# A change to a kernel

A Trainium2 kernel in raw Bass. Each change is traced through the code before it is run; then its result is given, and at the end why.

## The inputs

From the reference program:

~~~python
D_MODEL = 1024
BATCH = 1
SEQ = 256
DEPTH = 2
DEC_BATCH = 8
DEC_SEQ = 8
PAST_LEN = 2048
PAGE_SIZE = 128
HEAD_DIM = 128
DN_HEADS = 4
MOBA_HEADS = 4
DN_WIDTH = DN_HEADS * HEAD_DIM
MOBA_WIDTH = MOBA_HEADS * HEAD_DIM
MIX_WIDTH = DN_WIDTH + MOBA_WIDTH
DN_CONV = 4
DN_CHUNK = 64
MOBA_BLOCK = 256
MOBA_TOPK = 3
MOBA_QCHUNK = 32
SC_CONV = 3
FFN_CONV = 3
D_FF = 2816
N_ATT_LAYERS = (DEPTH + 1) // 2
N_CONV_LAYERS = DEPTH // 2
OFF_DN_QKV = 0
OFF_DN_Z = 3 * DN_WIDTH
OFF_DN_BETA = OFF_DN_Z + DN_WIDTH
OFF_DN_A = OFF_DN_BETA + DN_HEADS
OFF_MB_QKV = OFF_DN_A + DN_HEADS
IN_MIX_WIDTH = OFF_MB_QKV + 3 * MOBA_WIDTH
DEEPNORM_ALPHA = (2.0 * DEPTH) ** 0.25
DEEPNORM_BETA = (8.0 * DEPTH) ** -0.25
LN_EPS = 1e-5
NORM_EPS = 1e-6
NEG_INF = -1e30
kernel_name = "hybrid_gdn_moba_shortconv_step"
~~~

The reference program's inputs, by name, type and shape:

~~~text
x_prompt: float32 [1, 256, 1024]
x_sample: float32 [8, 8, 1024]
cache_k: float32 [1, 160, 128, 4, 128]
cache_v: float32 [1, 160, 128, 4, 128]
state_dn: float32 [1, 8, 4, 128, 128]
state_dn_conv: float32 [1, 8, 3, 1536]
state_sc_conv: float32 [1, 8, 2, 1024]
state_ffn_conv: float32 [2, 8, 2, 2816]
page_table: int32 [8, 16]
w_in_mix: float32 [1, 1024, 3592]
dn_conv_w: float32 [1, 4, 1536]
dn_a_log: float32 [1, 4]
dn_dt_bias: float32 [1, 4]
dn_norm_w: float32 [1, 128]
w_out_mix: float32 [1, 1024, 1024]
w_in_sc: float32 [1, 1024, 3072]
sc_conv_w: float32 [1, 3, 1024]
w_out_sc: float32 [1, 1024, 1024]
ln_mix_g: float32 [2, 1024]
ln_mix_b: float32 [2, 1024]
w_up: float32 [2, 1024, 5632]
ffn_conv_w: float32 [2, 3, 2816]
w_down: float32 [2, 2816, 1024]
ln_ffn_g: float32 [2, 1024]
ln_ffn_b: float32 [2, 1024]
~~~

## The kernel

This version passes the check below. Parts that the changes do not touch are left out, as marked.

~~~python
from contextlib import ExitStack
import concourse.bass as bass
from concourse import mybir
F32 = mybir.dt.float32
F32R = mybir.dt.float32r
I32 = mybir.dt.int32
ALU = mybir.AluOpType
ACT = mybir.ActivationFunctionType
AX = mybir.AxisListType
P = 128
D = 1024
KD = D // P
SEQ, NB, NT = 256, 8, 8
SMP = NB * NT
TOK = SEQ + SMP
H, HD = 4, 128
# ... lines 17 to 44 left out
PA_DN, PA_SC, PA_LMG, PA_LMB, PA_NW, PA_N = 0, 48, 72, 88, 104, 105
# ... lines 46 to 51 left out
v_hi v_lo v_mm o_row o_mm o_hi o_lo
# ... lines 53 to 59 left out
    def up(self, ins, name):
        self.made.append(name)
        assert self.names[len(self.made) - 1] == name, (name, len(self.made))
        ins.then_inc(self.sem, 1)
    def wait(self, eng, name):
        eng.wait_ge(self.sem, self.value[name])
# ... lines 66 to 70 left out
invu16 vn0 vn2 o0 st0 o2 ks1 stS0 vn1 stS1 o1 st1 stS2 stS3 oss0 oss1 oss2 oss3 kvT0 kvT1 kvT2 ps0 ps1 kvT3 kvT4 kvT5
pT0 pT1 pT2 po0 po1 f0_hist mean0 stat0 f0_tail0 f0_tail1 f0_tail2 f0_tail3 f0_tail4 f0_tail5 mean1 stat1
sc_hist sc_tail0 sc_tail1 f1_hist mean2 stat2 f1_tail0 f1_tail1 f1_tail2 f1_tail3 f1_tail4 f1_tail5 mean3 stat3 yT0
yT1 yT2 yT3 yT4 yT5
""".split(),
    "act": """
# ... lines 77 to 84 stand in the diff
msq3 lnv3 rstd3 ln3_0 ln3_1 ln3_2 ln3_3 ln3_4 ln3_5 ln3_6 ln3_7 y1 y3 y5
""".split(),
    "dve": """
gz xl0 xres0 xl1 xres1 xl2 xres2 xl3 xres3 xl4 xres4 xl5 xres5 xl6 xl7 xres6 xres7 ba gxa gx gone beta gsp g ug2
# ... lines 89 to 95 stand in the diff
r2_0 r2_1 r2_2 r2_3 r2_4 r2_5 r2_6 r2_7 mean2 vara2 var2 centred2
t2_2_0 t2_2_1 t2_2_2 xl2_0 t2_2_3 xl2_1 t2_2_4 xl2_2 t2_2_5 t2_2_6 xl2_4 t2_2_7 xl2_5 xl2_7 r3_0 r3_1 r3_2 r3_3 r3_4 r3_5 r3_6 r3_7 mean3 vara3 var3 centred3
t2_3_0 t2_3_1 t2_3_2 t2_3_3 t2_3_4 t2_3_5 t2_3_6 t2_3_7 y0 y2 y4
""".split(),
    "pool": """
# ... lines 101 to 115 left out
def trunk_program(nc, a, o):
    ctx = ExitStack()
    with ctx:
# ... lines 119 to 121 left out
        bank = [ctx.enter_context(nc.psum_tensor(f"bank{i}", [P, 512], F32)) for i in range(8)]
        raw = sb("raw", [P, 2 * KD * 512])
        hi = sb("hi", [P, 2, KD, 256], F32R)
        lo = sb("lo", [P, 2, KD, 256], F32R)
        xh = sb("xh", [P, KD, TOK], F32R)
        xl = sb("xl", [P, KD, TOK], F32R)
        xres = sb("xres", [P, KD, TOK])
        par = sb("par", [P, 3, P])
        ident = sb("ident", [P, P])
# ... lines 131 to 154 left out
        zsb = sb("zsb", [P, H, TOK], stack=s1)
# ... lines 156 to 178 left out
        qg = sb("qg", [P, H, TOK], stack=s2)
# ... lines 180 to 186 left out
        vring = sb("vring", [P, 4, 2, 512], stack=s3)
# ... lines 188 to 205 left out
        voh = sb("voh", [SMP, 512], F32R, stack=s3)
        vol = sb("vol", [SMP, 512], F32R, stack=s3)
# ... lines 208 to 225 left out
        PE, AC, DV, PO = step["pe"], step["act"], step["dve"], step["pool"]
# ... lines 227 to 257 left out
        oT = qk3[:, 0:4, 0:TOK]
# ... lines 259 to 264 left out
        def vec(pack, row):
            return par[:, pack, row:row + 1]
        par2 = par[:, :, :].rearrange("p a c -> p (a c)")
        l2n = sc0[:, 0:8 * LD].rearrange("p (c w) -> p c w", w=LD)
# ... lines 269 to 281 stand in the diff
        ALL, VALL = NB * UNITS, NB * VUNITS
        VALUES = {8: (1, 0), 10: (1, 1), 12: (1, 2), 14: (1, 3), 0: (2, 4), 2: (2, 5), 4: (2, 6), 5: (2, 7)}
        ROUND_V = {3: (1, 0), 5: (1, 1), 8: (1, 2), 10: (1, 3), 12: (1, 4), 14: (1, 5), 0: (2, 6), 2: (2, 7)}
        LAST_V = VALL - VUNITS
# ... lines 286 to 312 left out
        def _(sp_):
# ... lines 314 to 317 left out
            def slot_free(n):
                sp_.wait_ge(s["lo_done"], 2 * (n - 1))
                sp_.wait_ge(s["raw_in"], 32 * n)
            def load_whole(n, src, nk=KD):
                sp_.dma_start(weight(n)[:, 0:nk, :], src).then_inc(s["raw_in"], 32)
            sp_.dma_start(ptab[:, :], a["page_table"].rearrange("(a b) n -> a (b n)", a=1)).then_inc(s["pt_in"], 16)
            for landed, x in (("xleft_in", slice(0, 512)), ("xtok_in", slice(512, D))):
                sp_.dma_start(xtok[:, 0:2, x], a["x_prompt"][0].rearrange("(t p) d -> p t d", p=P)[:, :, x])\
                    .then_inc(s[landed], 16)
                sp_.dma_start(xtok[0:SMP, 2, x], a["x_sample"].rearrange("b t d -> (b t) d")[:, x]).then_inc(s[landed], 16)
            sp_.dma_start(weight(0)[:, :, 0:256], w_mix[:, :, 0:256]).then_inc(s["first_in"], 16)
            sp_.dma_start(weight(0)[:, :, 256:512], w_mix[:, :, 256:512]).then_inc(s["raw_in"], 32)
            for n in range(1, SLOT_MIX):
                if n == 1:
                    sp_.wait_ge(s["raw_in"], 32)
                if n > 1:
                    slot_free(n)
                c0 = 512 * n if n < 4 else 2056 + 512 * (n - 4)
                load_whole(n, w_mix[:, :, c0:c0 + 512])
            slot_free(S_OUT)
            load_whole(S_OUT, w_out[:, :, 0:512])
            sp_.wait_ge(s["pt_in"], 16)
            listed = {}
            def load_list(n):
                _, x = nc.values_load_multi_w_load_instructions(ptab[0:1, 4 * n:4 * n + 4], engines=[sp_.engine], min_val=0,
# ... lines 343 to 345 left out
            def load_pair(out, cache, landed, n):
                for u in range(2):
                    x = listed[2 * n + u]
                    sp_.dma_start(out[:, u, :], cache[bass.ds(x, 1)].rearrange("o p h d -> (o p) (h d)")).then_inc(s[landed], 16)
            for n in range(4 * NB + V_LAG // 2):
                if n < 4 * NB:
                    load_list(n)
                if n == 0:
                    PE.wait(sp_, "o1")
                    DV.wait(sp_, "qg1")
                if n == 1:
                    PE.wait(sp_, "stS2")
                if n == 2:
                    sp_.wait_ge(s["stores"], 16 * 7)
                if n < 4 * NB:
                    after(sp_, "kT_mm", 4 * (n - KS) + 4)
# ... lines 362 to 368 stand in the diff
                        after(sp_, "v_lo", m - VS + 1)
                        load_pair(vpages[m % VS], a["cache_v"][0], f"v_in{m % VS}", m)
                        listed.pop(2 * m), listed.pop(2 * m + 1)
            sp_.wait_ge(s["stores"], 16 * 11)
            sp_.wait_ge(s["kT_mm"], ALL)
            sp_.wait_ge(s["v_lo"], VALL - 4)
            slot_free(S_OUT + 1)
            load_whole(S_OUT + 1, w_out[:, :, 512:1024])
            def feed_forward(layer):
                w_up = a["w_up"][layer].rearrange("(k p) c -> p k c", p=P)
                w_dn = a["w_down"][layer].rearrange("(k p) c -> p k c", p=P)
                with sp_.Fori(0, SLOT_FFN) as i:
                    slot_free(i + S_UP[layer])
                    w = weight(i + S_UP[layer])
                    sp_.dma_start(w[:, :, 0:256], w_up[:, :, bass.ds(i * 256, 256)]).then_inc(s["raw_in"], 16)
                    sp_.dma_start(w[:, :, 256:512], w_up[:, :, bass.ds(i * 256 + DFF, 256)]).then_inc(s["raw_in"], 16)
                with sp_.Fori(0, 2) as i:
# ... lines 386 to 391 left out
            with sp_.Fori(0, 4) as i:
                slot_free(i + S_SC)
                w = weight(i + S_SC)
                sp_.dma_start(w[:, :, 0:256], w_sc[:, :, bass.ds(i * 256 + D, 256)]).then_inc(s["raw_in"], 16)
                sp_.dma_start(w[:, :, 256:512], w_sc[:, :, bass.ds(i * 256 + 2 * D, 256)]).then_inc(s["raw_in"], 16)
            with sp_.Fori(0, 2) as i:
                slot_free(i + (S_SC + 4))
                load_whole(i + (S_SC + 4), w_sc[:, :, bass.ds(i * 512, 512)])
            with sp_.Fori(0, SLOT_OUT) as i:
# ... lines 401 to 403 left out
            for i in range(6):
                half, tile = divmod(i, 3)
                x = slice(512 * half, 512 * half + 512)
                (AC if i % 2 else DV).wait(sp_, f"y{i}")
                y = o["y_p"][0, P * tile:P * tile + P, x] if tile < 2 else o["y_s"].rearrange("b t d -> (b t) d")[:, x]
                sp_.dma_start(y, hraw_y(tile)[:, x]).then_inc(s["y_out"], 16)
            sp_.wait_ge(s["y_out"], 16 * 6)
        @block.gpsimd
        def _(pool):
# ... lines 413 to 420 left out
            link(pool.memset(ident[:], 0.0))
            select(ident[:], [[-1, P]], 0, 1, 1.0, ALU.not_equal)
            PO.up(pool.memset(ones[:], 1.0), "ident_done")
            PAR = [(a["dn_conv_w"].rearrange("l k (c p) -> (l k c) p", p=P), 0, PA_DN, 48),
# ... lines 425 to 427 left out
                   (a["dn_norm_w"], 0, PA_NW, 1),
# ... lines 429 to 520 left out
            def queries_lo(b):
                pool.wait_ge(s["q_hi"], b + 1)
                pool.tensor_tensor(query_rows(b, 96), query_fp(b), query_rows(b, 32), ALU.subtract).then_inc(s["q_lo"], 1)
            DV.wait(pool, "rowc")
# ... lines 525 to 531 left out
            for n in range(LAST_V):
                pool.wait_ge(s["v_hi"], n + 1)
                pool.tensor_tensor(vls[n % 3], vpages[n % VS], vhs[n % 3], ALU.subtract).then_inc(s["v_lo"], 1)
# ... lines 535 to 557 left out
            def normed_lo(n, pack, row):
# ... lines 559 to 566 left out
                for m in range(KD):
                    if m not in POOL_X:
                        DV.wait(pool, f"xl{n}_{m}")
# ... lines 570 to 612 left out
        def _(act):
            def copy(out, in_):
                return act.activation(out, in_, ACT.Copy)
            def split_hi(n, p, landed="raw_in", count=32):
                act.wait_ge(s[landed], 32 * n + count)
                act.wait_ge(s["chunk_done"], 4 * n + (2 * p - 2 + CREDIT))
                copy(hi[:, p], weight(n)[:, :, 256 * p:256 * p + 256]).then_inc(s["hi_done"], 1)
# ... lines 620 to 652 left out
            mix_slot(3, lambda j: act.activation(zsb[:, j, :], bank[j][:, 0:TOK], ACT.Silu).then_inc(s["rel_act"], 1))
# ... lines 654 to 661 left out
            def to_heads(i):
                return lambda j: copy(mbh[:, 4 * i + j, :], bank[j][:, 0:TOK]).then_inc(s["rel_act"], 1)
# ... lines 664 to 695 left out
            for place_, t in enumerate(ORDER):
# ... lines 697 to 700 left out
                AC.up(act.activation(gate(EGC, t, n), gate(GC, t, n), ACT.Exp), f"egc{t}")
                act.activation(gate(KD_, t, n), gate(KD_, t, n), ACT.Exp)
                if t < 2:
                    act.activation(gate(EGL, t), gate(GL, t), ACT.Exp)
                else:
                    act.activation(eglS[:, :], small[:, 8:40], ACT.Exp)
# ... lines 707 to 709 left out
                if t:
                    AC.up(act.activation(t4(vnew[:, 0:H * n]), gcb[:, 0:H * n].rearrange("p (h c) -> p h c", h=H),
                                         ACT.Exp), f"egcb{t}")
                act.activation(dsc[0][0:n, 0:H * n], dsc[0][0:n, 0:H * n], ACT.Exp)
                AC.up(act.activation(dsc[1][0:n, 0:H * n], dsc[1][0:n, 0:H * n], ACT.Exp, scale=-1.0), f"decay{t}")
# ... lines 715 to 718 left out
                if t == LAST:
                    PE.wait(act, "ksT")
                    for u in range(2):
                        ins = copy(kq[:, 256 * u:256 * u + 256].rearrange("p (a t) -> p a t", t=NT),
                                   bank[7][:, :].rearrange("p (a u t) -> p a u t", u=2, t=NT)[:, :, u, :])
                    AC.up(ins, "ksTsb")
            for n, (l, t) in enumerate(INV):
                sz = TILES[t][1]
                if l == 0:
                    continue
                PE.wait(act, f"invw{n}")
                AC.up(copy(wsb[t][0:sz, 0:H * sz], bank[(0, 3, 6)[t]][0:sz, 0:H * sz]), f"wsb{n}")
            PE.wait(act, "vn0")
            AC.up(copy(vnew[:, :], bank[0][:, :]), "vnsb0")
            PE.wait(act, "vn2")
            AC.up(copy(vnewS, bank[7][0:SMP, :]), "vnsb2")
            PE.wait(act, "o0")
            AC.up(copy(oT[:, :, 0:128], t4(bank[1][:, :])), "oT0")
            PE.wait(act, "st0")
            PE.wait(act, "vn1")
            AC.up(copy(vnew[:, :], bank[0][:, :]), "vnsb1")
            PE.wait(act, "o1")
            AC.up(copy(oT[:, :, 128:256], t4(bank[1][:, :])), "oT1")
            for h in range(H):
                DV.wait(act, "oT2")
                AC.wait(act, "oT1")
                AC.up(act.activation(qg[:, h, :], oT[:, h, :], ACT.Square), f"osq{h}")
            def o_logs(hs):
                for h in hs:
                    PE.wait(act, f"oss{h}")
                    AC.up(act.activation(qg[:, h, :], bank[6 + h % 2][:, 0:TOK], ACT.Ln, scale=1.0 / HD, bias=eps6[:, 0:1]),
                          f"oln{h}")
            def kv_rows(cs):
                for i in cs:
                    n = TILES[i % 3][1]
# ... lines 754 to 783 stand in the diff
                    AC.wait(act, "kvtok5")
                    AC.up(copy(voh[:, :], kvtok[0:SMP, 1, 2, :]), "voh")
            def kT_hi(n):
                act.wait_ge(s["kT_mm"], n + 1)
                after(act, "s_mm", n - 2)
                copy(kTh[:, n % 3, :], bank[n % 3][:, :]).then_inc(s["kT_hi"], 1)
            def queries(b):
                act.wait_ge(s["q_fp"], b + 1)
                copy(query_rows(b, 32), query_fp(b)).then_inc(s["q_hi"], 1)
            def v_hi(n):
# ... lines 794 to 797 left out
                copy(vhs[n % 3], vpages[n % VS]).then_inc(s["v_hi"], 1)
            def exponentials(c):
                act.wait_ge(s["shifted"], c + 1)
                after(act, "pT_mm", c)
                act.activation(prob[0:32, 512:576], sbias[0:32, c % 2, 512:576], ACT.Exp, bias=shift[0:32, 2:3],
                               accum_out=dn[0:32, 2:3])
                for i in range(2):
                    x = slice(BLK * i, BLK * i + BLK)
                    ins = act.activation(prob[:, x], sbias[:, c % 2, x], ACT.Exp, bias=shift[:, i:i + 1],
                                         accum_out=dn[:, i:i + 1])
                ins.then_inc(s["p_exp"], 1)
            def turned(c):
                act.wait_ge(s["pT_mm"], c + 1)
                after(act, "v_mm", VUNITS * c)
                copy(pTs[:, 0:NPG, 0, :], bank[6][:, :].rearrange("p (j r) -> p j r", r=32))
                copy(pTs[0:SMP, NPG, 0, :], pTown_b).then_inc(s["pT_hi"], 1)
            def out_rows(d):
# ... lines 815 to 817 left out
                act.activation(orow[:, :], bank[5][0:SMP, :], ACT.Identity, scale=rinv[:, 2 * (d % 2) + 1:2 * (d % 2) + 2])\
                   .then_inc(s["o_row"], 1)
            def out_hi(d):
                act.wait_ge(s["o_mm"], d + 1)
                copy(xh[:, 4:8, SEQ + NT * d:SEQ + NT * d + NT], bank[6][:, 0:32].rearrange("p (h t) -> p h t", h=H))\
                    .then_inc(s["o_hi"], 1)
            o_logs((0, 1))
            queries(0)
            queries(1)
            kT_hi(0)
            kT_hi(1)
            for b in range(NB + 2):
# ... lines 830 to 837 stand in the diff
                        out_rows(b - 2)
                    if u == 7 and 1 <= b <= NB:
                        turned(b - 1)
                    if u in ROUND_V and 0 <= b - ROUND_V[u][0] < NB:
# ... lines 842 to 846 left out
            act.wait_ge(s["v_mm"], VALL)
# ... lines 848 to 853 left out
            def norm(n, gpack, grow, bpack, brow, following):
# ... lines 855 to 860 left out
                AC.up(act.activation(lnt[:, 3, :], lnt[:, 3, :], ACT.Exp, scale=-0.5), f"rstd{n}")
                for m in range(KD):
# ... lines 863 to 865 left out
                    out, name = (xh, f"lnh{n}_{m}") if n < 3 else (xres, f"ln{n}_{m}")
                    AC.up(act.activation(out[:, m, :], xres[:, m, :], ACT.Identity, bias=vec(bpack, brow + m)), name)
            cb3 = cb[:, :].rearrange("p (c w) -> p c w", w=WF)
            def history(name, n):
                PE.wait(act, f"{name}_hist")
                PO.wait(act, f"{name}_zero")
                AC.up(copy(cb3[:, 0:n, 258:338].rearrange("p c (b s) -> p c b s", s=10)[:, :, :, 0:2],
                           bank[6][:, 0:16 * n].rearrange("p (c b k) -> p c b k", c=n, b=NB)), f"{name}_hist")
            def tails(name, n, groups):
                for g in groups:
                    w = min(512, P * n - 512 * g)
                    PE.wait(act, f"{name}_tail{g}")
                    AC.up(copy(rows[0:18, 512 * g:512 * g + w], bank[TAIL_BANK[g % 3]][0:18, 0:w]), f"{name}_tail{g}")
            def feed_forward(layer):
                base = S_UP[layer]
                act.preload_act_table(ACT.Gelu)
                with act.Fori(0, SLOT_FFN) as i:
                    for j in (0, 1):
                        chunk(i + base, j)
                        copy(cb[:, bass.ds((2 * i + j) * WF + 2, SEQ)], bank[j][:, 0:SEQ])
                        copy(cb[:, bass.ds((2 * i + j) * WF + 258, 80)].rearrange("p (b s) -> p b s", s=10)[:, :, 2:10],
# ... lines 887 to 892 left out
                    for j in (0, 1):
                        act.wait_ge(s["h_done"], 2 * i + (KF * layer + j + 3))
                        copy(hh[:, bass.ds(2 * i + j, 1), :], hraw[:, j:j + 1, :]).then_inc(s["hh_done"], 1)
# ... lines 896 to 929 left out
            with act.Fori(0, 4) as i:
                n = i + S_SC
                for j in (0, 1):
                    chunk(n, j)
                    act.wait_ge(s["sc_prod"], 2 * i + (j + 1))
                    copy(hraw[:, j, :], bank[j][:, 0:TOK]).then_inc(s["rel_act"], 1)
# ... lines 936 to 955 left out
        def _(dve):
# ... lines 957 to 962 left out
            def tt(out, a_, b_, op):
                return dve.tensor_tensor(out, a_, b_, op)
# ... lines 965 to 969 left out
            for k in range(KD):
                if k == 6:
                    split_lo(0, 0)
                AC.wait(dve, f"xh{k}")
# ... lines 974 to 1051 left out
            for place_, t in enumerate(ORDER):
# ... lines 1053 to 1082 left out
                if t == 1:
                    AC.wait(dve, "egcb1")
                    DV.up(tt(qg[:, :, 128:256], qk3[:, 0:4, 128:256], t4(vnew[:, :]), ALU.mult), "qg1")
# ... lines 1086 to 1093 left out
            for n, (l, t) in enumerate(INV):
                sz = TILES[t][1]
                w, u, v = ((0, 1, 2), (3, 4, 5), (6, 7, 7))[t]
                if l == 0:
                    PE.wait(dve, f"invw{n}")
                    PO.wait(dve, f"lm{n}")
                    tt(t4(TT[t]), mid(ident[0:sz, 0:sz], H), t4(bank[w][0:sz, 0:H * sz]), ALU.subtract)
                    DV.up(tt(t4(T_[t]), mid(ident[0:sz, 0:sz], H), t4(lmb[n % 2][0:sz, 0:H * sz]), ALU.subtract), f"inv{n}")
                else:
                    PE.wait(dve, f"invu{n}")
                    off = 256 if t == 2 else 0
                    if l < (6, 6, 2)[t]:
                        tt(T_[t], T_[t], bank[u][0:sz, 0:H * sz], ALU.subtract)
                    DV.up(tt(TT[t], TT[t], bank[v][0:sz, off:off + H * sz], ALU.subtract), f"inv{n}")
# ... lines 1108 to 1139 left out
            DV.up(tt(oT[:, :, SEQ:TOK].rearrange("p h (b t) -> p h b t", t=NT),
# ... lines 1141 to 1151 left out
            def prompt(u):
                if u == 0:
                    DV.wait(dve, "spread")
                    DV.wait(dve, "oT2")
# ... lines 1156 to 1196 stand in the diff
                                 xh[:, 4:8, 128 * t:128 * t + 128], ALU.subtract), f"pol{t}")
                    AC.wait(dve, "voh")
                    DV.up(tt(vol[:, :], kvtok[0:SMP, 1, 2, :], voh[:, :], ALU.subtract), "vol")
            dve.memset(qp[:, :, :].bitcast(F32), 0.0)
            DV.up(dve.memset(qpf[:, :, :], 0.0), "rowc0")
            dve.memset(dn[:, :], 0.0)
            for i in range(2):
                tt(fold[:, 32 * i:32 * i + 32], ident[:, 0:32], ident[:, 32:64], ALU.add)
            DV.up(tt(prob[:, 0:32], ident[:, 64:96], ident[:, 96:128], ALU.add), "foldb")
            DV.wait(dve, "foldb")
            for i in range(2):
                ins = tt(fold[:, 32 * i:32 * i + 32], fold[:, 32 * i:32 * i + 32], prob[:, 0:32], ALU.add)
            DV.up(ins, "rowc")
            DV.wait(dve, "rowc")
# ... lines 1211 to 1215 left out
            def kT_lo(n):
                dve.wait_ge(s["kT_hi"], n + 1)
                tt(kTl[:, n % 3, :], bank[n % 3][:, :], kTh[:, n % 3, :], ALU.subtract).then_inc(s["kT_lo"], 1)
            def bias(b, pr):
                dve.wait_ge(s["s_mm"], b * UNITS + (8 * pr + 8))
                after(dve, "p_exp", b - 1)
                q = slice(64 * pr, 64 * pr + 64)
                dve.scalar_tensor_tensor(out=sbias[q, b % 2, 0:512], in0=bank[3 + pr][0:64, :], scalar=SCALE,
                                         in1=keyb[q, :], op0=ALU.mult, op1=ALU.add).then_inc(s["bias_hi"], 1)
            def bias_lo(b, pr):
# ... lines 1226 to 1228 left out
                q = slice(64 * pr, 64 * pr + 64)
# ... lines 1230 to 1260 left out
            def shifts(c):
# ... lines 1262 to 1267 left out
                for g in range(4):
                    tt(shift[32 * g:32 * g + 32, 0:2], pen_b[:, 2 * g:2 * g + 2], r1[:, 0:1].to_broadcast([32, 2]), ALU.subtract)
                dve.tensor_scalar(shift[0:32, 2:3], r1[:, 0:1], -1.0, None, ALU.mult).then_inc(s["shifted"], 1)
            def turned(c):
                dve.wait_ge(s["pT_hi"], c + 1)
                tt(pTs[:, 0:NPG, 1, :], bank[6][:, :].rearrange("p (j r) -> p j r", r=32), pTs[:, 0:NPG, 0, :], ALU.subtract)
                tt(pTs[0:SMP, NPG, 1, :], pTown_b, pTs[0:SMP, NPG, 0, :], ALU.subtract).then_inc(s["pT_lo"], 1)
# ... lines 1275 to 1279 left out
            def out_lo(d):
                dve.wait_ge(s["o_hi"], d + 1)
                x = slice(SEQ + NT * d, SEQ + NT * d + NT)
                tt(xl[:, 4:8, x], bank[6][:, 0:32].rearrange("p (h t) -> p h t", h=H), xh[:, 4:8, x], ALU.subtract)\
                    .then_inc(s["o_lo"], 1)
            def v_lo(n):
                dve.wait_ge(s["v_hi"], n + 1)
                tt(vls[n % 3], vpages[n % VS], vhs[n % 3], ALU.subtract).then_inc(s["v_lo"], 1)
            kT_lo(0)
            kT_lo(1)
            for b in range(NB + 2):
# ... lines 1291 to 1298 stand in the diff
                            bias_lo(b - 1, 1)
                        if u == 1:
                            maxima(b - 1)
                        if u == 2:
# ... lines 1303 to 1320 left out
                    if u in ROUND_V:
                        n = (b - ROUND_V[u][0]) * VUNITS + ROUND_V[u][1]
                        if LAST_V <= n < VALL:
                            if n == LAST_V:
                                dve.wait_ge(s["v_lo"], LAST_V)
                            v_lo(n)
# ... lines 1327 to 1333 left out
            def norm(n, gpack, grow, bpack, brow, following):
                def centre(m):
                    return tt(xres[:, m, :], xres[:, m, :], lnt[:, 4, :], ALU.subtract)
                def scaled(m):
                    if m >= KD - 2:
                        PO.wait(dve, f"centred{n}_{m}")
                    DV.up(dve.scalar_tensor_tensor(out=xres[:, m, :], in0=xres[:, m, :], scalar=vec(gpack, grow + m),
                                                   in1=lnt[:, 3, :], op0=ALU.mult, op1=ALU.mult), f"t2_{n}_{m}")
                def rest(m):
                    if n < 3 and m not in POOL_X:
                        DV.wait(dve, f"t2_{n}_{m}")
                        AC.wait(dve, f"lnh{n}_{m}")
                        DV.up(dve.scalar_tensor_tensor(out=xl[:, m, :], in0=xres[:, m, :], scalar=vec(bpack, brow + m),
                                                       in1=xh[:, m, :], op0=ALU.add, op1=ALU.subtract), f"xl{n}_{m}")
# ... lines 1348 to 1353 left out
                DV.up(tt(lnt[:, 3, :], bank[5][:, 0:TOK], lnt[:, 2, :], ALU.subtract), f"vara{n}")
# ... lines 1355 to 1478 left out
        def _(pe):
# ... lines 1480 to 1520 left out
            def mix_slot(i, **kw):
                project(i, xh, xl, KD, lambda j: pe.wait_ge(s["rel_act"], 4 * i + (j + 1)), lambda k: DV.wait(pe, f"xl{k}"), **kw)
# ... lines 1523 to 1592 left out
            def second_panel(k0, nk):
                project(6, xh, xl, nk, lambda j: pe.wait_ge(s["rel_act"], 24 + (j + 1)), nothing, k0, k0 == 0, k0 + nk == KD,
# ... lines 1595 to 1653 left out
            def outputs(t):
                AC.wait(pe, f"vnsb{t}")
                for h in range(H):
                    q = slice(P * h, P * h + P)
                    ins = mm(bank[1][:, q], vnew[:, q], IN[t][:, q], True, t == 0)
                    if t:
                        ins = mm(bank[1][:, q], spr[:, q], qg[:, h, P:2 * P], False, True)
                PE.up(ins, f"o{t}")
                for h in range(H):
                    q = slice(P * h, P * h + P)
# ... lines 1664 to 1686 left out
            for h in range(H):
                q = slice(P * h, P * h + P)
# ... lines 1689 to 1698 left out
            def o_sums(hs):
                for h in hs:
# ... lines 1701 to 1704 left out
                    PE.up(mm(bank[6 + h % 2][:, 0:TOK], ones[:, :], qg[:, h, :]), f"oss{h}")
            o_sums((0, 1))
            def kv_rows(cs):
                for i in cs:
                    at, n = TILES[i % 3]
                    for h in range(H):
                        ins = pe.transpose(bank[5 + i % 3][0:n, P * h:P * h + P], mbh[:, 4 + 4 * (i // 3) + h, at:at + n],
                                           ident[:, :])
                    PE.up(ins, f"kvT{i}")
            def prompt(stage):
                if stage == "sums":
                    o_sums((2, 3))
                if stage == "kv0":
                    AC.wait(pe, "oln3")
                    kv_rows(range(3))
                if stage == "scores":
                    AC.wait(pe, "kvtok2")
                    for h in range(H):
                        ins = mm(bank[5][:, P * h:P * h + P], mbh[:, h, 0:P], mbh[:, 4 + h, 0:P])
                    PE.up(ins, "ps0")
                    for h in range(H):
                        ins = mm(bank[6 + h // 2][:, 256 * (h % 2):256 * (h % 2) + 256], mbh[:, h, P:2 * P],
                                 mbh[:, 4 + h, 0:2 * P])
                    PE.up(ins, "ps1")
# ... lines 1729 to 1740 stand in the diff
                    for t in range(2):
                        for h in range(H):
                            for c in range(t + 1):
                                ins = mm(bank[5 + t][:, P * h:P * h + P], kvtok[:, 1, c, P * h:P * h + P],
                                         pT[:, 512 * (t + c) + P * h:512 * (t + c) + P * h + P], c == 0, c == t)
                        PE.up(ins, f"po{t}")
            AC.wait(pe, "vnsb1")
            AC.wait(pe, "oT1")
            DV.wait(pe, "rowc")
            def transpose(n):
                g, h = divmod(n, H)
                if h == 0:
                    pe.wait_ge(s[f"k_in{g % KS}"], 64 * (g // KS + 1))
                after(pe, "kT_lo", n - 2)
                for j in range(4):
                    ins = pe.transpose(bank[n % 3][:, P * j:P * j + P], kpages[g % KS][:, j, P * h:P * h + P], ident[:, :])
                ins.then_inc(s["kT_mm"], 1)
            def score(n):
                x, g, h = n // UNITS % 2, n // H, n % H
                pe.wait_ge(s["q_lo"], n // UNITS + 1)
# ... lines 1761 to 1778 left out
            def turn(c):
# ... lines 1780 to 1782 left out
                for j in range(4):
                    pe.transpose(bank[6][:, P * j:P * j + P], prob[:, P * j:P * j + P], ident[:, :])
                pe.transpose(pTown_b, prob[0:32, 512:576], ident[0:32, 0:32])
                mm(den_b, fold[:, :], dn[:, :]).then_inc(s["pT_mm"], 1)
            def values(n):
                d, w = divmod(n, VUNITS)
# ... lines 1789 to 1791 left out
                pe.wait_ge(s["v_lo"], n + 1)
# ... lines 1793 to 1797 left out
                if w == VUNITS - 1:
                    mm(bank[5][0:32, :], pTs[0:SMP, NPG, 0, :], vol[:, :], False, False)
                    ins = mm(bank[5][0:64, :], pTs[0:SMP, NPG, :, :].rearrange("p u r -> p (u r)"), voh[:, :], False, True)
# ... lines 1801 to 1810 left out
            for b in range(NB + 2):
                for u in range(UNITS):
                    n = b * UNITS + u
                    if n < ALL and u % 2 == 0:
                        for x in (n + 2, n + 3):
                            if x < ALL:
# ... lines 1817 to 1824 stand in the diff
                        values((b - VALUES[u][0]) * VUNITS + VALUES[u][1])
                    if u == 6 and 1 <= b <= NB:
                        if b == 1:
                            DV.wait(pe, "pol1")
                        turn(b - 1)
# ... lines 1830 to 1835 stand in the diff
            def stats(n):
                def mean(x, start, stop):
                    return mm(bank[4][:, 0:TOK], onesD[:, :], x, start, stop)
                def square(x, start, stop):
# ... lines 1840 to 1852 left out
            def normed_ready(n, k):
                if k in POOL_X:
                    PO.wait(pe, f"x{n}_{k}")
                else:
                    DV.wait(pe, f"xl{n}_{k}")
            hist_loads = [1]
            def history(name, n):
                hist_loads[0] += 1
                pe.wait_ge(s["hist_in"], 16 * hist_loads[0])
                for c in range(n):
                    ins = pe.transpose(bank[6][:, 16 * c:16 * c + 16], rows[32:48, P * c:P * c + P], ident[32:48, 32:48])
                PE.up(ins, f"{name}_hist")
            def tails(name, n, groups):
                PO.wait(pe, f"{name}_last")
                for g in groups:
                    if g >= 3:
                        AC.wait(pe, f"{name}_tail{g - 3}")
                    for c in range(4 * g, min(n, 4 * g + 4)):
                        ins = pe.transpose(bank[TAIL_BANK[g % 3]][0:18, P * (c % 4):P * (c % 4) + P],
                                           last2[:, 18 * c:18 * c + 18], ident[:, :])
                    PE.up(ins, f"{name}_tail{g}")
            def feed_forward(layer, n):
                base = S_UP[layer]
                with pe.Fori(0, SLOT_FFN) as i:
# ... lines 1877 to 1881 left out
                    project(i + base, xh, xl, KD, free, lambda k: normed_ready(n - 1, k))
# ... lines 1883 to 1901 left out
            project(S_OUT, xh, xl, 4, nothing, nothing, 4, False, True, (0,), 4)
            project(S_OUT, xh, xl, KD, nothing, nothing, panels=(1,))
            history("f0", KF)
            project(S_OUT + 1, xh, xl, KD, lambda j: DV.wait(pe, f"r0_{j}"), nothing)
# ... lines 1906 to 1954 left out
~~~

## The check

Each version is built for the chip and then run in the instruction-level simulator with its race detector on. The run must end, and the outputs must be finite and agree with the reference within bounds. A version can fail by a data race, a semaphore race, a deadlock, NaN or inf, wrong values, a read of memory that it has not written, or a refusal by the build. The simulator fills memory that was never written with NaN and refuses most reads of bytes that still belong to an earlier tile.

## Change 1, to the kernel above

~~~diff
--- before.py
+++ after.py
@@ -77,8 +77,8 @@
 xh0 xh1 xh2 xh3 xh4 xh5 xh6 xh7 par0 par1 par2 hist silu gexp dntail0 dntail1 dntail2 gln l2sq0 l2sq1 l2sq2 l2sq3
 l2sq4 l2sq5 l2sq6 l2sq7 ssln0 ssln1 ssln2 ssln3 rn0 ssln4 ssln5 ssln6 ssln7 rn1 egc2 egcb2 decay2 egc0 decay0
 egc1 egcb1 decay1 ksTsb wsb3 wsb4 wsb5 wsb6 wsb7 wsb8 wsb9 wsb10 wsb11 wsb12 wsb13 wsb14 wsb15 wsb16 vnsb0 vnsb2 oT0
-vnsb1 oT1 osq0 osq1 osq2 osq3 oln0 oln1 oln2 oln3 orn mixh_done kvtok0 kvtok1 kvtok2 kvtok3 kvtok4 kvtok5 pexp0 pexp1
-pexp2 pexp3 pexp4 pexp5 pexp6 pexp7 pTsb0 pTsb1 pTsb2 poh0 poh1 voh sq0_0 sq0_1 sq0_2 sq0_3 sq0_4 sq0_5
+vnsb1 oT1 osq0 osq1 osq2 osq3 oln0 oln1 oln2 oln3 orn0 orn1 kvtok0 kvtok1
+mixh0 kvtok2 mixh1 pexp0 pexp1 pexp2 pexp3 pexp4 pexp5 kvtok3 pexp6 pexp7 kvtok4 kvtok5 pTsb0 pTsb1 pTsb2 poh0 poh1 voh sq0_0 sq0_1 sq0_2 sq0_3 sq0_4 sq0_5
 sq0_6 sq0_7 msq0 lnv0 rstd0 lnh0_0 lnh0_1 lnh0_2 lnh0_3 lnh0_4 lnh0_5 lnh0_6 lnh0_7 f0_hist f0_tail0 f0_tail1 f0_tail2 f0_tail3 f0_tail4 f0_tail5 sq1_0 sq1_1 sq1_2 sq1_3 sq1_4 sq1_5 sq1_6
 sq1_7 msq1 lnv1 rstd1 lnh1_0 lnh1_1 lnh1_2 lnh1_3 lnh1_4 lnh1_5 lnh1_6 lnh1_7 sc_hist sch0 sch1 sch2 sch3 sch4 sch5 sch6 sch7 sc_tail0 sc_tail1 sq2_0 sq2_1 sq2_2 sq2_3 sq2_4 sq2_5 sq2_6
 sq2_7 msq2 lnv2 rstd2 lnh2_0 lnh2_1 lnh2_2 lnh2_3 lnh2_4 lnh2_5 lnh2_6 lnh2_7 f1_hist f1_tail0 f1_tail1 f1_tail2 f1_tail3 f1_tail4 f1_tail5 sq3_0 sq3_1 sq3_2 sq3_3 sq3_4 sq3_5 sq3_6 sq3_7
@@ -89,7 +89,8 @@
 qknorm qkn gcl2 cumsb2 dmax2 dmat2 ug0 mask2 La2 intra2 L2 tok2 qg2 gcl0 cumsb0 dmax0 dmat0 ug1 mask0 La0 intra0 L0
 tok0 gcl1 cumsb1 dmax1 dmat1 mask1 La1 intra1 L1 tok1 qg1 inv0 inv1 inv2 rhsa2 rhs2 spread inv3 inv4 inv5 inv6 inv7 inv8
 inv9 inv10 inv11 inv12 inv13 inv14 inv15 inv16 vnm0 state0 rhsa1 rhs1 vnm1 oT2 stS0 vnm2 statea state1 stS1 vnm3 stS2
-stS3 rowc0 foldb rowc on1 mixo mixl_done plog0 pmaxa0 pmax0 plog1 pmaxa1 pmax1 prec0 pnorm0 prec1 pnorm1 pol0 pol1 vol
+stS3 rowc0 foldb rowc on10 on11 mixo0 mixo1 mixl0 mixl1
+plog0 pmaxa0 pmax0 plog1 pmaxa1 pmax1 prec0 pnorm0 prec1 pnorm1 pol0 pol1 vol
 r0_0 r0_1 r0_2 r0_3 r0_4 r0_5 r0_6 r0_7 mean0 vara0 var0 centred0
 t2_0_0 t2_0_1 t2_0_2 xl0_0 t2_0_3 xl0_1 t2_0_4 xl0_2 t2_0_5 t2_0_6 xl0_4 t2_0_7 xl0_5 xl0_7 r1_0 r1_1 r1_2 r1_3 r1_4 r1_5 r1_6 r1_7 mean1 vara1 var1 centred1
 t2_1_0 t2_1_1 t2_1_2 xl1_0 t2_1_3 xl1_1 t2_1_4 xl1_2 t2_1_5 t2_1_6 xl1_4 t2_1_7 xl1_5 xl1_7 scp0 schl0 scp1 schl1 scp2 schl2 scp3 schl3 scp4 schl4 scp5 schl5 scp6 schl6 scp7 schl7 sc_gated
@@ -269,13 +270,13 @@
         vr = vring[:, :, :, :].rearrange("p a j c -> p (a j c)")
         pl0 = vr[:, 0:512].rearrange("p (h c) -> p h c", h=H)
         pl1 = vr[:, 512:1536].rearrange("p (h c) -> p h c", h=H)
-        pT = vr[:, 1536:3072]
-        PROMPT = {0: "sums", 1: "kv0", 4: "scores", 6: "kv1", 11: "turn", 13: "values"}
+        pT = vr[:, 2048:3584]
+        PROMPT = {0: "sums", 2: "kv0", 7: "scores", 10: "kv1", 15: "turn", 17: "turn1", 19: "values"}
         vh = hi[:, 1].rearrange("p k c -> p (k c)").rearrange("p (w j c) -> p w j c", w=2, c=512)
         vl = lo[:, 1].rearrange("p k c -> p (k c)").rearrange("p (w j c) -> p w j c", w=2, c=512)
         spare_raw = raw[:, 0:4096].rearrange("p (j c) -> p j c", c=512)
         kpages = [kring[:, 1], kring[:, 0], spare_raw[:, 0:4]]
-        vpages = [vring[:, i] for i in range(4)] + [spare_raw[:, 4:6], spare_raw[:, 6:8]]
+        vpages = [spare_raw[:, 4:6], spare_raw[:, 6:8]] + [vring[:, i] for i in range(4)]
         KS, VS = len(kpages), len(vpages)
         V_LAG = 12
         UNITS, VUNITS = 16, 8
@@ -362,7 +363,9 @@
                     k = kpages[n % KS]
                     load_pair(k[:, 0:2], a["cache_k"][0], f"k_in{n % KS}", 2 * n)
                     load_pair(k[:, 2:4], a["cache_k"][0], f"k_in{n % KS}", 2 * n + 1)
-                if n == V_LAG // 2:
+                if n == V_LAG // 2 + 1:
+                    PE.wait(sp_, "pT2")
+                if n == V_LAG // 2 + 2:
                     PE.wait(sp_, "po1")
                 for m in (2 * n - V_LAG, 2 * n - V_LAG + 1):
                     if m >= 0:
@@ -754,30 +757,38 @@
                     PE.wait(act, f"kvT{i}")
                     AC.up(copy(kvtok[0:n, i // 3, i % 3, :], bank[5 + i % 3][0:n, :]), f"kvtok{i}")
             def prompt(u):
-                if u == 0:
-                    o_logs((2, 3))
+                if u in (0, 1):
+                    o_logs((2 + u,))
+                if u == 1:
                     act.preload_act_table(ACT.Exp)
+                if u in (2, 3):
+                    x = slice(2 * u - 4, 2 * u - 2)
                     AC.wait(act, "oln3")
-                    AC.up(act.activation(qg[:, :, :], qg[:, :, :], ACT.Exp, scale=-0.5), "orn")
-                if u == 3:
-                    DV.wait(act, "mixo")
-                    AC.up(copy(xh[:, 0:4, :], oT), "mixh_done")
+                    AC.up(act.activation(qg[:, x, :], qg[:, x, :], ACT.Exp, scale=-0.5), f"orn{u - 2}")
+                if u == 5:
                     act.wait_ge(s["stores"], 16 * 7)
-                    kv_rows(range(3))
-                if u == 7:
-                    kv_rows(range(3, 6))
-                if u in (8, 9):
-                    for h in range(H):
-                        t, i = u - 8, 4 * (u - 8) + h
+                    DV.wait(act, "on11")
+                    kv_rows((0, 1))
+                if u in (6, 7):
+                    x = slice(2 * u - 12, 2 * u - 10)
+                    DV.wait(act, f"mixo{u - 6}")
+                    AC.up(copy(xh[:, x, :], oT[:, x, :]), f"mixh{u - 6}")
+                if u == 6:
+                    kv_rows((2,))
+                if 9 <= u <= 12:
+                    for i in (2 * u - 18, 2 * u - 17):
+                        t, h = divmod(i, H)
                         DV.wait(act, f"pmax{t}")
                         x = pl0[:, h, :] if t == 0 else pl1[:, h, :]
                         AC.up(act.activation(x, x, ACT.Exp, bias=pst[:, 0, i:i + 1], accum_out=pst[:, 1, i:i + 1]),
                               f"pexp{i}")
-                if u == 12:
-                    for g in range(3):
+                if 11 <= u <= 13:
+                    kv_rows((u - 8,))
+                if u in (16, 18):
+                    for g in ((0, 1) if u == 16 else (2,)):
                         PE.wait(act, f"pT{g}")
-                        AC.up(copy(pT[:, 512 * g:512 * g + 512], bank[5 + g][:, :]), f"pTsb{g}")
-                if u == 15:
+                        AC.up(copy(pT[:, 512 * g:512 * g + 512], bank[(5, 6, 5)[g]][:, :]), f"pTsb{g}")
+                if u == 20:
                     for t in range(2):
                         PE.wait(act, f"po{t}")
                         AC.up(copy(xh[:, 4:8, 128 * t:128 * t + 128], t4(bank[5 + t][:, :])), f"poh{t}")
@@ -830,8 +841,7 @@
                 for u in range(UNITS):
                     if b * UNITS + u + 2 < ALL:
                         kT_hi(b * UNITS + u + 2)
-                    if b == 0:
-                        prompt(u)
+                    prompt(b * UNITS + u)
                     if u == 4 and 1 <= b <= NB:
                         exponentials(b - 1)
                     if u == 6 and 2 <= b:
@@ -1156,41 +1166,44 @@
                     for i in range(4):
                         dve.tensor_scalar(keyb[:, PAGE * i:PAGE * i + PAGE], c128[:, :], spread[:, i:i + 1], spread[:, 4:5],
                                           ALU.subtract, ALU.mult)
-                if u == 1:
-                    AC.wait(dve, "orn")
-                    DV.up(tt(oT, oT, qg[:, :, :], ALU.mult), "on1")
-                if u == 2:
-                    DV.wait(dve, "on1")
-                    DV.up(dve.scalar_tensor_tensor(out=oT, in0=oT, scalar=vec(0, PA_NW), in1=zsb[:, :, :], op0=ALU.mult,
-                                                   op1=ALU.mult), "mixo")
-                if u == 4:
-                    AC.wait(dve, "mixh_done")
-                    DV.up(tt(xl[:, 0:4, :], oT, xh[:, 0:4, :], ALU.subtract), "mixl_done")
-                if u == 5:
+                if u in (3, 4):
+                    x = slice(2 * u - 6, 2 * u - 4)
+                    AC.wait(dve, f"orn{u - 3}")
+                    DV.up(tt(oT[:, x, :], oT[:, x, :], qg[:, x, :], ALU.mult), f"on1{u - 3}")
+                if u in (5, 6):
+                    x = slice(2 * u - 10, 2 * u - 8)
+                    DV.wait(dve, f"on1{u - 5}")
+                    DV.up(dve.scalar_tensor_tensor(out=oT[:, x, :], in0=oT[:, x, :], scalar=vec(0, PA_NW), in1=zsb[:, x, :],
+                                                   op0=ALU.mult, op1=ALU.mult), f"mixo{u - 5}")
+                if u in (7, 8):
+                    x = slice(2 * u - 14, 2 * u - 12)
+                    AC.wait(dve, f"mixh{u - 7}")
+                    DV.up(tt(xl[:, x, :], oT[:, x, :], xh[:, x, :], ALU.subtract), f"mixl{u - 7}")
+                if u == 8:
                     PE.wait(dve, "ps0")
                     DV.up(dve.scalar_tensor_tensor(out=pl0, in0=t4(bank[5][:, :]), scalar=SCALE, in1=promptb[:, :, 128:256],
                                                    op0=ALU.mult, op1=ALU.add), "plog0")
-                if u == 6:
+                if u == 9:
                     PE.wait(dve, "ps1")
                     for q in range(2):
                         ins = dve.scalar_tensor_tensor(out=pl1[:, 2 * q:2 * q + 2, :],
                                                        in0=bank[6 + q][:, :].rearrange("p (h c) -> p h c", h=2), scalar=SCALE,
                                                        in1=promptb[:, 2 * q:2 * q + 2, :], op0=ALU.mult, op1=ALU.add)
                     DV.up(ins, "plog1")
-                if u in (5, 6):
-                    t, x = u - 5, (pl0, pl1)[u - 5]
+                if u in (8, 10):
+                    t, x = (u - 8) // 2, (pl0, pl1)[(u - 8) // 2]
                     DV.wait(dve, f"plog{t}")
                     DV.up(dve.tensor_reduce(pst[:, 2, 4 * t:4 * t + 4], x, AX.X, ALU.max), f"pmaxa{t}")
                     DV.wait(dve, f"pmaxa{t}")
                     DV.up(dve.tensor_scalar(pst[:, 0, 4 * t:4 * t + 4], pst[:, 2, 4 * t:4 * t + 4], -1.0, None, ALU.mult),
                           f"pmax{t}")
-                if u in (10, 11):
-                    t, x = u - 10, (pl0, pl1)[u - 10]
+                if u in (11, 13):
+                    t, x = (u - 11) // 2, (pl0, pl1)[(u - 11) // 2]
                     AC.wait(dve, f"pexp{4 * t + 3}")
                     DV.up(dve.reciprocal(pst[:, 2, 4 * t:4 * t + 4], pst[:, 1, 4 * t:4 * t + 4]), f"prec{t}")
                     DV.wait(dve, f"prec{t}")
                     DV.up(tt(x, x, last(pst[:, 2, 4 * t:4 * t + 4], 128 + 128 * t), ALU.mult), f"pnorm{t}")
-                if u == 15:
+                if u == 20:
                     for t in range(2):
                         AC.wait(dve, f"poh{t}")
                         DV.up(tt(xl[:, 4:8, 128 * t:128 * t + 128], t4(bank[5 + t][:, :]),
@@ -1291,8 +1304,7 @@
                 for u in range(UNITS):
                     if b * UNITS + u + 2 < ALL:
                         kT_lo(b * UNITS + u + 2)
-                    if b == 0:
-                        prompt(u)
+                    prompt(b * UNITS + u)
                     if 1 <= b <= NB:
                         if u == 0:
                             bias(b - 1, 1)
@@ -1729,12 +1741,16 @@
                 if stage == "kv1":
                     DV.wait(pe, "plog1")
                     kv_rows(range(3, 6))
-                if stage == "turn":
+                if stage in ("turn", "turn1"):
                     AC.wait(pe, "kvtok5")
                     for g, (x, c0, t) in enumerate(((pl0, 0, 0), (pl1, 0, 1), (pl1, P, 1))):
+                        if (g < 2) != (stage == "turn"):
+                            continue
                         DV.wait(pe, f"pnorm{t}")
+                        if g == 2:
+                            AC.wait(pe, "pTsb0")
                         for h in range(H):
-                            ins = pe.transpose(bank[5 + g][:, P * h:P * h + P], x[:, h, c0:c0 + P], ident[:, :])
+                            ins = pe.transpose(bank[(5, 6, 5)[g]][:, P * h:P * h + P], x[:, h, c0:c0 + P], ident[:, :])
                         PE.up(ins, f"pT{g}")
                 if stage == "values":
                     AC.wait(pe, "pTsb2")
@@ -1817,8 +1833,8 @@
                                 transpose(x)
                         for x in (n, n + 1):
                             score(x)
-                    if b == 0 and u in PROMPT:
-                        prompt(PROMPT[u])
+                    if n in PROMPT:
+                        prompt(PROMPT[n])
                     if u in VALUES and 0 <= b - VALUES[u][0] < NB:
                         if (b, u) == (1, 8):
                             DV.wait(pe, "vol")
@@ -1830,6 +1846,8 @@
                     if u == 9 and 2 <= b:
                         outputs_of(b - 2)
                     if u == 14 and b < NB:
+                        if b == 0:
+                            AC.wait(pe, "kvtok5")
                         own_scores(b)
                     if (b, u) == (NB, 1):
                         project(S_OUT, xh, xl, 4, nothing, nothing, stop=False, panels=(0,), ends=False)
~~~

### Trace

1. Hunks in order.
- Name lists of `act` and `dve`: `orn`, `mixh_done`, `on1`, `mixo`, `mixl_done` each become a pair; `kvtok*` and `pexp*` interleave.
- `pT` moves from vring floats 1536:3072 to 2048:3584; `PROMPT` becomes 0, 2, 7, 10, 15, 17, 19; `vpages` puts the two `spare_raw` slots first.
- SP queue: waits `pT2` at n=7 and `po1` at n=8, in place of `po1` at n=6.
- ACT `prompt` spread over steps 0 to 20; `pT2` evacuated from bank 5.
- ACT loop calls `prompt(b * UNITS + u)`.
- DVE `prompt` spread over steps 0 to 20, halves of `oT`, `qg`, `zsb`, `xh`, `xl`.
- DVE loop likewise.
- PE `turn`/`turn1` on banks 5, 6, 5, with a wait on `pTsb0`.
- PE loop: `if n in PROMPT`; a wait on `kvtok5` before `own_scores(0)`.

2. Name order on ACT, since `up` asserts it. Before the loop: oln0, oln1. Steps: 0 oln2; 1 oln3; 2 orn0; 3 orn1; 5 kvtok0, kvtok1; 6 mixh0 then kvtok2 (the `u in (6, 7)` block stands first); 7 mixh1; 9 pexp0,1; 10 pexp2,3; 11 pexp4,5 then kvtok3; 12 pexp6,7 then kvtok4; 13 kvtok5; 16 pTsb0,1; 18 pTsb2; 20 poh0, poh1, voh. The list reads "orn0 orn1 kvtok0 kvtok1 mixh0 kvtok2 mixh1 pexp0 … pexp5 kvtok3 pexp6 pexp7 kvtok4 kvtok5 pTsb0". Equal.

3. Name order on DVE: 3 on10, 4 on11, 5 mixo0, 6 mixo1, 7 mixl0, 8 mixl1, plog0, pmaxa0, pmax0; 9 plog1; 10 pmaxa1, pmax1; 11 prec0, pnorm0; 13 prec1, pnorm1; 20 pol0, pol1, vol. The list agrees. On PE: oss2,3 / kvT0-2 / ps0, ps1 / kvT3-5 / pT0, pT1 / pT2 / po0, po1, the unchanged order. Waits for a removed name in an unprinted line cannot be excluded, but no printed line has one.

4. Do the new steps deadlock? At even n PE turns n+2, n+3 and scores n, n+1 before `prompt(PROMPT[n])`. ACT at step u first runs `kT_hi(u+2)`, needing PE step u (or u-1), and DVE runs `kT_lo(u+2)` after it.
- PE 2 (kv0) waits oln3, ACT 1, which needs oss3 of PE 0.
- DVE 3 waits orn0 (ACT 2), DVE 4 waits orn1 (ACT 3).
- ACT 5 waits on11 (DVE 4) and kvT1 (PE 2). ACT 6 waits mixo0 (DVE 5); DVE 5's `kT_lo(7)` needs `kT_hi(7)`, issued at ACT 5 before its prompt. ACT 7 waits mixo1 (DVE 6).
- PE 7 waits kvtok2 (ACT 6). DVE 7 and 8 wait mixh0 and mixh1 (ACT 6, 7), then ps0 (PE 7). All backward.

5. Later steps. ACT 9 waits pmax0 (DVE 8). PE 10 waits plog1 (DVE 9), whose `kT_lo(11)` needs PE 8. ACT 11 waits pmax1 (DVE 10) and kvT3 (PE 10). DVE 11 waits pexp3 (ACT 10), DVE 13 waits pexp7 (ACT 12). PE 14 waits kvtok5 (ACT 13), whose `kT_hi(15)` needs PE 12. PE 15 waits pnorm1 (DVE 13). ACT 16 waits pT1 (PE 15) after `kT_hi(18)`, needing PE 16's turns, which come after PE 15. PE 17 waits pTsb0 (ACT 16). ACT 18 waits pT2 (PE 17). PE 19 waits pTsb2 (ACT 18). ACT 20 waits po1 (PE 19); DVE 20 waits poh1 and voh (ACT 20). ACT's `exponentials(0)` follows `prompt(20)`, so even if `shifts(0)` sits after DVE 20 there is no cycle. PE 22 waits pol1 (DVE 20), PE 24 waits vol. No cycle in the printed waits.

6. Banks 5, 6, 7. kvT0-2 fill 5, 6, 7 after oln3 has read 6 and 7. ps0 and ps1 write them after kvtok2, whose ACT count also covers kvtok0,1. kvT3-5 write them after plog1, whose DVE count covers plog0. pT0 and pT1 write 5 and 6 after kvtok5. pT2 writes bank 5 again: `AC.wait(pe, "pTsb0")` closes it. po0 (5) and po1 (6) follow pTsb2, hence also pTsb1. turn(0) writes bank 6 after pol1; the first `values` writes bank 5 after vol. The Trainium skill's PSUM page makes any two engines on one bank and quadrant a collision; each handover above has a wait.

7. Bank 7 and `own_scores(0)` at PE 14. Its output lines are left out. If it writes bank 7, could it hit kvT5 while ACT reads it? The new `AC.wait(pe, "kvtok5")` answers that. Afterwards pT2 no longer touches bank 7, so nothing in prompt disturbs own scores until DVE reads them. This is consistent with the choice of (5, 6, 5).

8. vring bytes. pl0 is 0:512, pl1 512:1536, both inside vring slots 0 and 1 (0:2048). pT is 2048:3584, inside slots 2 and 3 (2048:4096); no overlap between pl1 and pT, and the end 3584 is in bounds. `vpages` now maps m=0,1 to spare_raw 4:8, m=2,3 to vring 0,1, m=4,5 to vring 2,3.

9. SP loads: m = 2n-12, 2n-11. n=6 gives m=0,1 into spare; n=7 gives m=2,3 after pT2; n=8 gives m=4,5 after po1. Are pl0 and pl1 dead at pT2? pT0-2 are their last readers; the PE page says MATMULs complete in program order, so the pT2 count covers pT0 and pT1; ACT and DVE accesses precede pnorm, on which PE waited. Is pT dead at po1? po0 and po1 are its only readers, and po1 is last. Closed by the two waits. m=6 returns to spare after v_lo 1, and m=8 to vring 0 by the same `m - VS + 1` rule.

10. Spare region two trips earlier than before. n=6 first passes `after(sp_, "kT_mm", 16)`, reached at PE 12, and the 7 stores waited at n=2, where spare_raw 0:4 of the same weight slot is already overwritten. Any other tenant of floats 2048:4096 would be in left-out lines; PE 12 lies after plog1, so prompt-phase inputs read up to DVE 9 are also covered.

11. SP progress: the wait for pT2 at n=7 stands after key group 7 is issued (transposes 28-31, from PE 26). PE 17 and 19 need groups up to 5. No deadlock. ACT 19's `v_hi(0)` needs m=0, loaded at n=6; m=2 is first copied at (1, 8), step 24.

12. kvtok0,1 formerly followed mixo; now they wait only on11. If `kvtok` shared bytes with `qg`, on11 is the last reader of qg (on10 is earlier on DVE). If it shared bytes with `zsb`, mixo would still be reading at DVE 5 and 6. The allocation lines are left out, so no overlap can be shown; the explicit on11 wait fits an overlap with qg alone.

13. Halves: orn0 writes qg[:, 0:2], on10 reads it; mixo0, mixh0 and mixl0 use 0:2, the second calls 2:4. `slice(2*u-6, 2*u-4)` at u=3 is 0:2 and at u=4 is 2:4; at u=5, 6 `2*u-10` and at u=7, 8 `2*u-14` give the same. ACT `2*u-12` at u=6 is 0:2. pexp: u=9 gives i=0,1 and u=12 gives 6,7. All heads are covered. Exp loading follows oln3 at u=1, after the last Ln.

14. Overlap of the prompt tail with batch 0's softmax: DVE pst use ends at 13, before maxima(0) at step 17; `prob` is rewritten at ACT 20 and is not a prompt operand. Nothing printed collides.

15. Weighing: no certain fault. The riskiest new accesses are the value-page DMA into vring 0 and 1, closed by `PE.wait(sp_, "pT2")`, and kvtok0,1 written before mixo1, resting on `DV.wait(act, "on11")` and an unprinted layout. The forecast is a pass, with a data race the residual risk.

Verdict before the run: it passes the check (chance of passing: 77 in 100).

### Result

The version failed with a data race.

~~~text
RaceCondition: Single-core race (core 0)
WRITE(raw) without proper synchronization with prior op WRITE(raw) that updates v_in0 to 336, but this WRITE only waited on v_in0 >= 320. Both are SDMA packets (numbered per (queue, engine) ring, over the whole run, in the order their producers registered them): prior is packets on HWDGE queue of SP (qSPDynamicHW) engines 0,1,2,3,4,5,6,7,8,9,10,11,12,13,14,15 (#262 on engine 0); current is packets on HWDGE queue of SP (qSPDynamicHW) engines 0,1,2,3,4,5,6,7,8,9,10,11,12,13,14,15 (#270 on engine 0): same ring (engine 0), but no packet from #262 up to (not including) #270 carries DMB or WB, and a [cut]
Prior Instruction I-2114 :  SP DMACopy wait:S[v_lo]>=55 out=[dt.float32@raw_set+2048:[[8192, 128], [1, 512]], R64[SP_bcreg0_lo:SP_bcreg0_hi]] in=[dt.float32@cache_v_set:R[SP_tmp_2001][[512, 128], [1, 512]], R64[SP_bcreg0_lo:SP_bcreg0_hi]] queue=qSPDynamicHW mode=Copy oob_is_err=True cce_op=AluOpType.bypass single_packet=False ant_dge_precooked=True  update:S[v_in0]+=16
Current Instruction I-2130 :  SP DMACopy wait:S[raw_in]>=256 out=[dt.float32@raw_set:[[8192, 128], [512, 8], [1, 512]]] in=[dt.float32@w_out_mix_set+512:[[1024, 128], [131072, 8], [1, 512]]] queue=qSPDynamicHW mode=Copy oob_is_err=True cce_op=AluOpType.bypass single_packet=False ant_dge_precooked=True  update:S[raw_in]+=32
~~~

## Trying a fix

The current write is `load_whole(S_OUT + 1, ...)` into `raw_set` floats 0:4096; its printed `raw_in>=256` comes from `slot_free`. The prior write puts the first page of a value pair at float 2048; its `v_lo>=55` is `m - VS + 1` with VS 6, so m is 60. It raises `v_in0` from ten pairs (320) to 336. The message is cut after "and a". The SP wait `VALL - 4` is 60, covering m up to 59. In the old `vpages` the spare slots ended with m=58 and 59; the reordered line gives them m=60 and 61. The repair must wait for the subtraction of m=61, count 62, since `v_lo` follows `v_hi` and the landing. Changing this count keeps the new page order, which the waits for `pT2` at n=7 and `po1` at n=8 rely on.

~~~diff
--- before.py
+++ after.py
@@ -375,5 +375,5 @@
             sp_.wait_ge(s["stores"], 16 * 11)
             sp_.wait_ge(s["kT_mm"], ALL)
-            sp_.wait_ge(s["v_lo"], VALL - 4)
+            sp_.wait_ge(s["v_lo"], VALL - 2)
             slot_free(S_OUT + 1)
             load_whole(S_OUT + 1, w_out[:, :, 512:1024])
~~~

Count 62 puts both last spare pairs, m=60 and 61, landed and read before the weight load; m=62 and 63 lie in vring 0 and 1. No cycle shows: all value loads are issued before this wait, and the last subtractions need no `S_OUT + 1` weights. The remaining risk is a second fault after this point, likely only where a left-out line reuses vring bytes under a count tuned to the old order. A pass is expected. Chance of passing: 88 in 100.

The patched version passed the check.

The pass confirms the repair: the fault is cured without added order beyond need, since 62 is the smallest count that covers the pair of pages m=61. That `v_hi` waits for its pair to land stands in left-out lines; the pass agrees with it. The weight load now also waits for the subtractions of the last two spare pairs, m=60 and 61; the new order of slots stays. No other printed place carries the same constant. The forecast's remark on reused vring bytes was a guess at left-out lines. The patched version was not run on a chip.

## Why change 1 failed

The rule is the code's own: a raw slot takes new weights only after its last value page has been read. Before the change `VALL - 4` was exactly enough. A chip could be harmed: the Trainium skill's DMA page says DMAs on one engine and queue are not ordered in their writes, so page data could land over weights, or weights could reach a page before its readers do.

The trace in hindsight. Step 9 stopped short and step 10 failed. Step 9 remapped the pages only for m = 0 to 8 and closed with the `m - VS + 1` rule, without running the last trip, m = 60 to 63. Step 10 looked only for tenants of the spare region before the pages. Its sentence that any other tenant of floats 2048:4096 would be in left-out lines is false: `load_whole(S_OUT + 1, ...)` is printed.

No step visited `sp_.wait_ge(s["v_lo"], VALL - 4)`, an unchanged line whose constant encodes the old slot order.

Step 15 therefore named vring 0 and 1 and kvtok0,1 as the riskiest new accesses, while the exposed bytes were spare_raw. It mentioned a data race only as residual risk, without this place.

To carry over. When a change reorders the slots of a ring, recompute for each slot the last index that lands in it, and compare that with every unchanged wait whose constant releases the slot's memory to a later tenant.
